# A change to a kernel

A Trainium2 kernel in raw Bass. Each change is traced through the code before it is run; then its result is given, and at the end why.

## The inputs

From the reference program:

~~~python
D_MODEL = 1024
BATCH = 1
SEQ = 256
DEPTH = 1
D_FF = 2816
HEAD_DIM = 64
NSA_HEADS = 8
NSA_KV_GROUPS = 2
NSA_HPG = NSA_HEADS // NSA_KV_GROUPS
CMP_BLOCK = 32
CMP_STRIDE = 16
CMP_HIDDEN = 256
SEL_BLOCK = 64
SEL_TOP_N = 16
SEL_Q_BLOCK = 64
WINDOW = 512
WIN_Q_BLOCK = 128
FOX_HEADS = 8
FOX_Q_BLOCK = 128
MEM_LEN = 256
MEM_HEADS = 4
MEM_HEAD_DIM = D_MODEL // MEM_HEADS
NUM_BUCKETS = 32
MAX_DISTANCE = 128
RMS_EPS = 1e-6
NEG_INF = -1e30
FORCE_BONUS = 1e4
NSA_Q = NSA_HEADS * HEAD_DIM
NSA_KV = NSA_KV_GROUPS * HEAD_DIM
FOX_W = FOX_HEADS * HEAD_DIM
IN_SPLITS = (NSA_Q, NSA_KV, NSA_KV, NSA_KV, NSA_KV, NSA_KV, NSA_KV, 3 * NSA_HEADS,
             FOX_W, FOX_W, FOX_W, FOX_HEADS, D_MODEL, D_MODEL)
IN_WIDTH = NSA_Q + 6 * NSA_KV + 3 * NSA_HEADS + 3 * FOX_W + FOX_HEADS + 2 * D_MODEL
DEPTH_2 = 2
N_A_LAYERS = DEPTH_2 // 2
N_B_LAYERS = DEPTH_2 - N_A_LAYERS
RWKV_HEADS = D_MODEL // HEAD_DIM
GN_EPS = 64e-5
N_Q_HEADS = D_MODEL // HEAD_DIM
N_KV_HEADS = 2
def setup_inputs(seed=0):
    out = dict(first_inputs(seed))
    for name, value in second_inputs(seed + 1).items():
        if name != "x":
            out[name + "_2"] = value
    return out
def setup_inputs(seed=0):
    import zlib
    import numpy as np
    out = dict(_drawn_inputs(seed))
    spreads = {}
    factors = {'ffn1_norm': 4.266,
     'mix_norm': 4.044,
     'cmp_pos_k': 4.257,
     'mem_q_norm': 8.0,
     'mem_kv_norm': 8.0,
     'ffn2_norm': 5.422,
     'ln_mix_2': 2.677,
     'a_w1_2': 8.0,
     'a_w2_2': 8.0,
     'a_gn_g_2': 5.337,
     'a_gn_b_2': 4.672,
     'kv_norm_2': 8.0,
     'k_gain_2': 8.0,
     'b_q_gain_2': 8.0,
     'b_sinks_2': 45.44}
    for name, (base, spread) in spreads.items():
        noise = np.random.default_rng([zlib.crc32(name.encode()), seed]).standard_normal(out[name].shape)
        drawn = base * np.exp(spread * noise) if base else spread * noise
        out[name] = __import__('jax').numpy.asarray(drawn.astype(out[name].dtype))
    for name, factor in factors.items():
        out[name] = (out[name] * factor).astype(out[name].dtype)
    return out
~~~

## The kernel

This version passes the check below. Parts that the changes do not touch are left out, as marked.

~~~python
from contextlib import ExitStack
import itertools
import numpy as np
import concourse.bass as bass
from concourse import mybir
P = 128
SEQ = 256
TT = SEQ // P
D = 1024
KC = D // P
HD = 64
D_FF = 2816
# ... lines 13 to 52 left out
FIRST = {}
_at = 0
for _name, _n in SECTIONS:
    FIRST[_name] = _at
    _at += _n
TILES = _at
RAW = [FIRST[name] + n for name, count in (("cmp0", 2), ("cmp1", 2), ("lora_a", 1), ("lora_g", 1), ("v", 4)) for n in range(count)]
# ... lines 60 to 73 left out
    out, at = {}, 0
# ... lines 75 to 84 left out
    def one(self, n=1):
        self.total += n
        return self.handle, n
    def at(self, k):
        assert self.base + k > 0
        return self.handle, self.base + k
# ... lines 91 to 107 left out
def build(nc, a, out):
    ctx = ExitStack()
    with ctx:
# ... lines 111 to 113 left out
        def sig(name):
            if name not in signals:
                signals[name] = Signal(ctx.enter_context(nc.semaphore(name)))
            return signals[name]
        def sb(stack, name, shape, dtype=F32, place=None):
            start = -(-(SBUF_END - nc.sbuf_bytes_remaining) // 32) * 32
            if place is not None and (place - start) % LINE:
                pad = (place - start) % LINE
                stack.enter_context(nc.sbuf_tensor(f"{name}_pad{nc.next_id()}", [P, pad // 4], F32))
# ... lines 123 to 128 left out
        def pair(stack, name, shape, place=AT_MOVING):
# ... lines 130 to 133 left out
        e.sig, e.sb, e.stage, e.pair, e.over = sig, sb, stage, pair, over
# ... lines 135 to 147 left out
        e.ps = ctx.enter_context(nc.psum_tensor("ps", [P, 8, 512], F32))
# ... lines 149 to 152 left out
        e.tile_done = Signal(ctx.enter_context(nc.semaphore("tile_done")))
# ... lines 154 to 175 left out
def feed(e, sp, upto):
    last = min(TILES, upto + RING)
    while e.issued < last:
        g = e.issued
        former = g - RING
        if former in RAW:
            multiplied(e, sp, former)
        elif former >= 0:
            sp.wait_ge(e.tile_lo.handle, 2 * place_in_cut(former) + 2)
        sp.dma_start(e.ring[:, g % RING, :], e.a.stream[g]).then_inc(e.loaded[g % RING].handle, 16)
        e.issued += 1
def multiplied(e, eng, g, half=1):
    eng.wait_ge(e.tile_done.handle, 2 * g + half + 1)
# ... lines 189 to 191 left out
    tile, before = CUT[n // 2], n - SPLIT
# ... lines 193 to 198 left out
def heads_after(e, act, done):
    while may_split(e.hi_issued, done):
        n = e.hi_issued
        tile, before = CUT[n // 2], n - SPLIT
        if n % 2 == 0:
            act.wait_ge(e.loaded[tile % RING].handle, 16 * (tile // RING + 1))
        if before >= 0:
            multiplied(e, act, CUT[before // 2], before % 2)
# ... lines 207 to 218 left out
def tile_after(e, eng, g):
    split_before(e, eng, g + 1)
    multiplied(e, eng, g)
# ... lines 222 to 227 left out
def arrived_raw(e, pe, g):
    pe.wait_ge(e.loaded[g % RING].handle, 16 * (g // RING + 1))
    return e.ring[:, g % RING, :]
# ... lines 231 to 244 left out
def span(n, width):
    return slice(n * width, (n + 1) * width)
def col_to_T(e, pe, g, src, bank, arrives=None, between=None):
    for m in range(2):
# ... lines 249 to 254 left out
        mm.then_inc(*e.tile_done.one())
        if between and m == 0:
            between()
def half_col_to_T(e, pe, g, half, src, bank):
    w = chunks_of(arrived(e, pe, g, half))
    for k in range(KC):
        mm = product(pe, e.ps[:, bank, span(half, SEQ)], cut(w, ALL, k, ALL), cut(src, ALL, k, ALL), k == 0, k == KC - 1)
    mm.then_inc(*e.tile_done.one())
def col_to_natural(e, pe, g, src, bank):
# ... lines 264 to 270 left out
    mm.then_inc(*e.tile_done.one(2))
def row_to_T(e, pe, g, src, k0, first, last, bank=4):
# ... lines 273 to 275 left out
    if last:
# ... lines 277 to 282 left out
        mm.then_inc(*e.tile_done.one(2))
        return
    for k in range(2):
# ... lines 286 to 288 left out
        mm.then_inc(*e.tile_done.one())
def split_scaled(e, act, dve, factor, dst, tmp, whole=None):
    turned, scaled, headed = e.sig("x_turned"), e.sig("x_scaled"), e.sig("x_hi_ready")
# ... lines 292 to 299 left out
    for n in range(5):
        if n < 4:
            dve.wait_ge(*turned.at(n + 1))
# ... lines 303 to 332 left out
def add_to_residual(e, dve, b, scale, last_tile, bank=4):
    if b < 3:
        dve.wait_ge(*e.sig("acc_ready").since(b + 1))
    else:
        multiplied(e, dve, last_tile)
# ... lines 338 to 383 left out
def first_to_T(e, pe, g, src, bank):
# ... lines 385 to 390 left out
    mm.then_inc(*e.tile_done.one(2))
# ... lines 392 to 415 left out
        mm = pe.matmul(e.ps[:, bank, span(t, P)], e.norm[:, 2, t:t + 1].to_broadcast([P, P]), const(e, "ident"),
                       start=True, stop=True)
# ... lines 418 to 425 left out
def ffn_stage(e, section, width, gated, scale, outs):
# ... lines 427 to 430 left out
    g0 = FIRST[section]
    depth = 3
    act_done, whole_ready, hi_ready, hidden_ready, scaled, chain = (
        e.sig(x) for x in ("gate_ready", "hidden_whole_ready", "hidden_hi_ready", "hidden_ready", "gate_scaled", "dve_step"))
# ... lines 435 to 443 left out
    with Open(nc) as block, ExitStack() as stack:
# ... lines 445 to 450 left out
        def _(sp):
            feed(e, sp, g0 + per * steps)
# ... lines 453 to 510 left out
        def _(dve):
# ... lines 512 to 519 left out
            for j in range(steps):
                both = whole[:, j % 2, :]
                if gated:
                    rests_before(e, dve, up_tile(j, 0) + 1)
                    multiplied(e, dve, up_tile(j, 0))
# ... lines 525 to 543 left out
                if j >= depth:
                    multiplied(e, dve, down_tile(j - depth))
# ... lines 546 to 572 left out
def out_stage(e, section, src, outs, beside=None, ready=None, needs=(1, 2, 3, 4)):
    e.stage()
    g0 = FIRST[section]
    with Open(e.nc) as block:
        @block.sync
        def _(sp):
            feed(e, sp, g0 + 4)
# ... lines 580 to 608 left out
def load_stage(e):
# ... lines 610 to 614 left out
    with Open(nc) as block:
        mark_tail(e)
        @block.sync
        def _(sp):
# ... lines 619 to 625 left out
            feed(e, sp, 2 - RING)
# ... lines 627 to 629 left out
            feed(e, sp, 0)
# ... lines 631 to 663 left out
def attention_stage(e, units, follows, fillers=(), hT=None, beside=None, tail=None):
# ... lines 665 to 667 left out
    (scores_ready, max_ready, sums_ready, weights_ready, turned, copied, values_ready, stored, filled,
# ... lines 669 to 675 left out
    with (Open(nc) if tail else nc.Block()) as block, ExitStack() as stack:
# ... lines 677 to 687 left out
        if last_tile >= 0:
            @block.sync
            def _(sp):
                feed(e, sp, last_tile + 1)
        @block.tensor
        def _(pe):
            for step in range(n + 3):
# ... lines 695 to 705 left out
                if 0 <= u < n:
                    blocks = units[u].keys // P
                    pe.wait_ge(*weights_ready.at(u + 1))
                    if u >= 1:
                        pe.wait_ge(*copied.at(u))
# ... lines 711 to 715 left out
                    tr.then_inc(*turned.one())
                u = step - 3
                if 0 <= u < n:
                    pe.wait_ge(*copied.at(u + 1))
# ... lines 720 to 738 left out
        def _(act):
            for step in range(n + 2):
                if beside:
                    beside.first_scalar(act, step)
                if 1 <= step <= len(fillers):
                    g, half, dst = fillers[step - 1]
                    multiplied(e, act, g, half)
                    act.activation(dst, e.ps[:, 7, span(half, SEQ)], ACT.Copy).then_inc(*filled.one())
                u = step - 2
                if u >= 0:
                    act.wait_ge(*turned.at(u + 1))
# ... lines 750 to 753 left out
                    act.activation(pT[:, u % 2, 0:width], src, ACT.Copy).then_inc(*copied.one())
# ... lines 755 to 767 left out
        def _(dve):
            link = Chain(dve, dve_chain)
            for step in range(n + 3):
                if beside:
                    beside.first_vector(dve, step)
                if step < n:
                    dve.wait_ge(*scores_ready.at(step + 1))
                    if step >= DEPTH:
                        dve.wait_ge(*turned.at(step - DEPTH + 1))
# ... lines 777 to 813 left out
def mixer_section(e):
    nc = e.nc
    with ExitStack() as stack:
# ... lines 817 to 832 left out
        turned = e.over("y_turned", m.ab, [P, 2, KC, SEQ], F32R)
        m.y = turned[:, 0], turned[:, 1]
# ... lines 835 to 839 left out
        attention_stage(e, [nsa_unit(e, m, t, i) for t in range(TT) for i in range(HPG)]
                        + [fox_unit(e, m, t, j) for t in range(TT) for j in range(2)], FIRST["up"],
                        fillers=[(FIRST["gates"] + n - 1, half, m.ab[:, 2 * n + 2 + half, :])
# ... lines 843 to 857 left out
class BiasRow:
    def __init__(self, e, stack):
# ... lines 860 to 863 left out
        self.loaded, self.stored, self.table_done, self.copied = (
# ... lines 865 to 872 left out
    def vector(self, dve, bank):
        dve.wait_ge(*self.table_done.at(1))
        dve.tensor_copy(self.row[:, :], self.e.ps[0:HEADS, bank, :]).then_inc(*self.copied.one())
    def store(self, act):
        act.wait_ge(*self.copied.at(1))
# ... lines 878 to 882 left out
def mixer_front(e, m):
    e.stage()
    nc = e.nc
    g, gf = FIRST["mix"], FIRST["gate_first"]
    raw_tiles = FIRST["cmp0"], FIRST["cmp1"]
    gates_from = [gf, FIRST["gate_next"], FIRST["gates"], FIRST["gates"] + 1]
# ... lines 889 to 891 left out
    evacuated = [e.sig("act_evacuated"), e.sig("dve_evacuated")]
# ... lines 893 to 909 left out
    turned = {1: (m.q[:, 0:2, :], s), 2: (m.q[:, 2:4, :], s), 3: (m.ksw[:, :, :], 1.0), 5: (m.qf[:, 0:2, :], s),
# ... lines 911 to 915 left out
    with Open(nc) as block, ExitStack() as stack:
# ... lines 917 to 926 left out
        def _(sp):
            bias.sync(sp)
            feed(e, sp, g + 9)
            sp.wait_ge(*summed.at(1))
            sp.dma_start(e.forget_dram, m.forget[0:HEADS, 4, :]).then_inc(*forget_stored.one(16))
            feed(e, sp, g + 10)
# ... lines 933 to 935 left out
            feed(e, sp, gates_from[FILLERS] + 1)
        @block.tensor
        def _(pe):
            def gate_logits():
                pe.wait_ge(*misc_split.at(1))
                pe.wait_ge(*bias.copied.at(1))
# ... lines 942 to 980 left out
            def hidden_products(half):
                raw = [arrived_raw(e, pe, raw_tiles[half] + kind).rearrange("p (m k n) -> p m k n", m=2, k=KC)
# ... lines 983 to 988 left out
                mm.then_inc(*e.tile_done.one(4))
# ... lines 990 to 1035 left out
        def _(act):
# ... lines 1037 to 1046 left out
            for n in range(1, N):
# ... lines 1048 to 1063 left out
                if n in natural:
                    multiplied(e, act, g + n)
# ... lines 1066 to 1069 left out
            def copy_filler(n):
                if n != 1:
                    split_before(e, act, gates_from[n] + 1)
                multiplied(e, act, gates_from[n])
# ... lines 1074 to 1078 left out
            multiplied(e, act, raw_tiles[1] + 1)
# ... lines 1080 to 1094 left out
        def _(dve):
# ... lines 1096 to 1101 left out
            multiplied(e, dve, g)
# ... lines 1103 to 1109 left out
            for n in range(1, N):
# ... lines 1111 to 1134 left out
                if n in turned:
                    multiplied(e, dve, g + n)
                    dst, factor = turned[n]
# ... lines 1138 to 1275 left out
def up_stage(e, m, memory):
    e.stage()
    nc = e.nc
    g0 = FIRST["up"]
# ... lines 1280 to 1283 left out
    with Open(nc) as block:
# ... lines 1285 to 1287 left out
        def _(sp):
            sp.dma_start(memory.raw[:, :, :], e.a.mem).then_inc(*memory.loaded.one(16))
            feed(e, sp, g0 + 4)
# ... lines 1291 to 1303 left out
        def _(pe):
            for n in range(4):
                if n >= 2:
                    pe.wait_ge(*y_done.at(n - 1))
                for mt in range(2):
# ... lines 1309 to 1313 left out
                    mm.then_inc(*e.tile_done.one())
# ... lines 1315 to 1360 left out
def memory_stage(e, memory, om):
# ... lines 1362 to 1364 left out
    evacuated = [e.sig("act_evacuated"), e.sig("dve_evacuated")]
    sums, mean, root, inverse, spread, spread_copied = (
        e.sig(x) for x in ("mem_sums_done", "mem_mean_ready", "mem_root_ready", "mem_inverse_ready", "mem_scale_spread",
                           "mem_scale_ready"))
    (scores_ready, max_ready, sums_ready, weights_ready, turned, turned_copied, values_ready, headed, split, chain) = (
        e.sig(x) for x in ("scores_ready", "max_ready", "sums_ready", "weights_ready", "weights_turned", "turned_copied",
                           "values_ready", "memory_headed", "memory_split", "dve_step"))
    split.mark()
    g_k, g_q, g_v = FIRST["memk"], FIRST["memq"], FIRST["memv"]
# ... lines 1374 to 1376 left out
    with Open(nc) as block, ExitStack() as stack:
# ... lines 1378 to 1381 left out
        def _(sp):
            feed(e, sp, g_k + 12)
        @block.tensor
        def _(pe):
# ... lines 1386 to 1393 left out
            def turn(t):
                pe.wait_ge(*weights_ready.at(t + 1))
                for h in range(MEM_HEADS):
                    for kb in range(TT):
                        tr = pe.transpose(e.ps[:, 2 * t + h // 2, span(2 * (h % 2) + kb, P)], scores[t][:, h, span(kb, P)],
                                          const(e, "ident"))
                tr.then_inc(*turned.one())
# ... lines 1401 to 1425 left out
            for n in range(4):
                col_to_natural(e, pe, g_v + n, memory.T, 4 + n)
                if n in (1, 2):
                    turn(n - 1)
# ... lines 1430 to 1442 left out
        def _(act):
# ... lines 1444 to 1447 left out
            for n in range(12):
                if n == 8:
                    heads_after(e, act, 2 * g_v)
# ... lines 1451 to 1457 left out
                if 4 <= n < 8:
                    multiplied(e, act, g_k + n)
# ... lines 1460 to 1462 left out
                if n >= 8:
                    multiplied(e, act, g_k + n)
# ... lines 1465 to 1470 left out
                if n in (9, 10):
                    t = n - 9
                    act.wait_ge(*turned.at(t + 1))
# ... lines 1474 to 1482 left out
        def _(dve):
# ... lines 1484 to 1502 left out
            for n in range(12):
                if n == 8:
                    largest(0)
                    rests_after(e, dve, 2 * g_v)
# ... lines 1507 to 1510 left out
                if n < 4:
                    if n == 0:
                        dve.wait_ge(*spread_copied.at(1))
                    multiplied(e, dve, g_k + n)
# ... lines 1515 to 1528 left out
def rwkv_section(e):
    with ExitStack() as stack:
# ... lines 1531 to 1539 left out
        w.before, w.cum, w.ep = big(stack, "before", "cum", "ep")
        w.bT, w.h, w.xx = e.spare[0], e.spare[1], e.sq
        w.kmT, w.em = w.h, w.xx
        with ExitStack() as inner:
# ... lines 1544 to 1553 left out
            w.mixed_v = e.over("mixed_values", w.mixed[0], [P, KC, SEQ])
# ... lines 1555 to 1572 left out
def rwkv_norm_vector(e, w, dve):
    link = Chain(dve, e.sig("dve_step"))
    means = e.ps[:, 0, 0:2 * TT].rearrange("p (t w) -> p w t", w=2)
    dve.tensor_tensor(w.gain[:, :], small(e, "final_norm"), small(e, "ln_mix0"), ALU.mult)
    dve.tensor_scalar(w.keep[:, :], small(e, "mu")[:, 0:KC], -1.0, 1.0, ALU.mult, ALU.add)
    dve.wait_ge(*e.sig("sums_done").at(1))
    link.done(dve.tensor_scalar(e.norm[:, 5, :], means[:, 0], RMS_EPS, RMS_EPS * RMS_EPS, ALU.mult, ALU.add))
    dve.tensor_scalar(e.norm[:, 0, :], means[:, 0], RMS_EPS, None, ALU.add)
    dve.tensor_tensor(e.norm[:, 1, :], means[:, 1], e.norm[:, 5, :], ALU.add).then_inc(*e.sig("mean_ready").one())
    dve.wait_ge(*e.sig("root_ready").at(1))
# ... lines 1583 to 1589 stand in the diff
    (xx_ready, xs_ready, headed, split, evacuated, lora_in, lora_hidden, lora_out, lora_copied, tail_loaded) = (
        e.sig(x) for x in ("token_shift_ready", "xs_ready", "x_hi_ready", "mixed_ready", "act_evacuated",
                           "lora_in_done", "lora_hidden_ready", "lora_out_done", "lora_out_copied", "load0"))
    (cum_ready, exps, squared, sums_done, root, inv_ready, spread, rk_ready, weights_ready, bonus_done, spread_read) = (
        e.sig(x) for x in (
            "cum_ready", "decays_ready", "kk_squared", "kk_sums_done", "root_ready", "kk_inverse_ready",
            "kk_inverse_spread", "rk_ready", "bonus_weights_ready", "bonus_done", "x_scaled"))
    ones, restarts, scale_in, scale_out = (e.sig(x) for x in ("ones_ready", "restarts_ready", "state_scale_in",
                                                              "state_scale_ready"))
# ... lines 1599 to 1602 left out
    first = [FIRST["r"], FIRST["k"]]
    g_a, g_g = FIRST["lora_a"], FIRST["lora_g"]
# ... lines 1605 to 1611 left out
    xs = {R: w.gT, K: w.bT, V: w.mixed_v, GW: w.ep, GA: w.cum, GG: channels(flat(w.v[:, :, :]))}
# ... lines 1613 to 1622 left out
    with nc.Block() as block:
        @block.sync
        def _(sp):
            sp.dma_start(g2_tail, e.a.g2_tail).then_inc(*tail_loaded.one(16))
            feed(e, sp, g_g)
# ... lines 1628 to 1634 left out
        def _(dve):
            h, xx = w.h, w.xx
            link = Chain(dve, e.sig("dve_step"))
            def mix(n, chunks=range(KC)):
                for k in chunks:
# ... lines 1640 to 1683 left out
            for i in range(4):
# ... lines 1685 to 1691 left out
                if i == 3:
                    multiplied(e, dve, first[R] + 3)
# ... lines 1694 to 1741 left out
            multiplied(e, dve, first[K] + 3)
# ... lines 1743 to 1758 left out
        def _(pe):
            rwkv_norm_tensor(e, w, pe)
            keep_busy(e, pe, 20, 7)
            def lora_a_in():
                weights = arrived_raw(e, pe, g_a)[:, 0:D].rearrange("p (k n) -> p k n", k=KC)
                pe.wait_ge(*xs_ready.at(6))
                for k in range(KC):
                    pe.matmul(e.ps[0:64, 4, 0:SEQ], weights[:, k, 0:64], xs[GW][:, k, :], start=(k == 0), stop=(k == KC - 1))
                    mm = pe.matmul(e.ps[64:P, 5, 0:SEQ], weights[:, k, 64:P], xs[GA][:, k, :],
                                   start=(k == 0), stop=(k == KC - 1))
                mm.then_inc(*lora_in.one())
            def lora_a_out():
                weights = arrived_raw(e, pe, g_a)[:, D:2 * D]
                pe.wait_ge(*lora_hidden.at(2))
                for b in range(4):
                    pe.wait_ge(*evacuated.at(b + 1))
                    for m in range(2):
                        at, to = span(2 * b + m, P), span(m, SEQ)
                        pe.matmul(e.ps[:, b, to], weights[0:64, at], hid_a[0:64, :], start=True, stop=True)
                        mm = pe.matmul(e.ps[:, 4 + b, to], weights[64:P, at], hid_a[64:P, :], start=True, stop=True)
                    if b < 3:
                        mm.then_inc(*lora_out.one())
                mm.then_inc(*e.tile_done.one(2))
            gate_tail = small(e, "g1_tail").rearrange("p (k n) -> p k n", k=KC)
            def lora_g_tail(chunks):
                for k in chunks:
# ... lines 1785 to 1787 left out
            def lora_g_in():
                weights = arrived_raw(e, pe, g_g)[:, 0:D].rearrange("p (k n) -> p k n", k=KC)
                for k in range(KC):
                    mm = pe.matmul(e.ps[:, 2, 0:SEQ], weights[:, k, :], xs[GG][:, k, :], start=(k == 0), stop=(k == KC - 1))
# ... lines 1792 to 1807 left out
            def first_values():
                weights = arrived_raw(e, pe, FIRST["v"]).rearrange("p (m k n) -> p m k n", m=2, k=KC)
                for t in range(TT):
                    for k in range(KC):
                        mm = pe.matmul(e.ps[:, VALUE_BANK, span(t, 256)].rearrange("p (m n) -> p m n", m=2),
                                       xs[V][:, k, span(t, P)], weights[:, :, k, :], start=k == 0, stop=k == KC - 1)
# ... lines 1814 to 1821 left out
            mm.then_inc(*e.tile_done.one(2))
# ... lines 1823 to 1844 left out
        def _(act):
# ... lines 1846 to 1849 left out
            def lora_bank(dst, bias, n):
                if n % 4 < 3:
                    act.wait_ge(*lora_out.at(n % 4 + 1))
                else:
                    multiplied(e, act, g_a)
# ... lines 1855 to 1861 left out
            heads_after(e, act, 2 * FIRST["r"])
# ... lines 1863 to 1873 left out
            for i in range(4):
# ... lines 1875 to 1881 left out
                multiplied(e, act, first[R] + i)
# ... lines 1883 to 1887 left out
            for i in range(4):
# ... lines 1889 to 1897 left out
                multiplied(e, act, first[K] + i)
# ... lines 1899 to 1925 left out
def rwkv_views(w):
# ... lines 1927 to 1930 left out
    v.turned = flat(w.ep).rearrange("p (s n) -> p s n", s=UNITS)
# ... lines 1932 to 1940 left out
def rwkv_inverses(e, w):
# ... lines 1942 to 1944 left out
    (diag_done, diag_read, gram_done, gram_copied, solved, cleared, emptied, turned, copied, t16_placed, a16_placed,
# ... lines 1946 to 1955 left out
    upper = lambda q: slice(q * BLK, q * BLK + BLK // 2)
    units = lambda g: span(g, UNITS // 2)
    kept = lambda n: w.block[:, n, :].unsqueeze(1).to_broadcast([P, UNITS // 2, BLK])
    ident = const(e, "ident")
    blocks = lambda bank, q: e.ps[q, bank, :].rearrange("p (s n) -> p s n", s=UNITS // 2)
    place = lambda s: (s // (2 * PAIRS), s % (2 * PAIRS) // PAIRS, s % PAIRS)
    quad = lambda i, par: 4 * (i // 2) + 2 * par + i % 2
    low, high = slice(0, BLK // 2), slice(BLK // 2, BLK)
    lora_out, gate_copied, bonus_done, reads_ready, values_copied = (e.sig(x) for x in (
# ... lines 1965 to 1971 stand in the diff
        gu, diag = (e.sb(stack, f"diagonal_{x}", [P, UNITS, BLK]) for x in ("upper", "plain"))
        gd, t16, step = v.gram[:, :, 0:BLK], v.n.rearrange("p j i -> p (j i)").rearrange("p (s n) -> p s n", s=UNITS), v.step
        t32 = gu
        @block.sync
        def _(sp):
            feed(e, sp, g_v + 4)
        @block.gpsimd
        def _(pool):
            flat = v.inv.rearrange("p j i -> p (j i)")
            pool.memset(flat, 0.0).then_inc(*cleared.one())
            pool.wait_ge(*cleared.at(1))
            pool.memset(flat[:, 0:BLK * BLK:BLK + 1], 1.0).then_inc(*unit_placed.one())
            pool.wait_ge(*solved.at(1))
            pool.memset(step.rearrange("p s n -> p (s n)"), 0.0).then_inc(*emptied.one())
            pool.wait_ge(*bonus_done.at(1))
            pool.wait_ge(*reads_ready.at(2))
            pool.memset(v.turned[0:BLK, :, BLK:2 * BLK], 0.0)
            pool.memset(v.full.rearrange("p s n -> p (s n)"), 0.0).then_inc(*cleared.one())
        @block.tensor
        def _(pe):
# ... lines 1992 to 1995 left out
            def gram(i):
                for k in range(4):
                    for par in range(2):
                        b, ar = operands(4 * quad(i, par) + k, slice(0, P), slice(0, P))
                        mm = pe.matmul(e.ps[:, quad_bank[i][par], span(k, P)], b, ar, start=True, stop=True)
                mm.then_inc(*gram_done.one())
            for g in range(2):
# ... lines 2003 to 2009 left out
                if g == 1:
                    pe.wait_ge(*values_copied.at(1))
# ... lines 2012 to 2015 left out
            def gate_out():
                weights = arrived_raw(e, pe, g_g)[:, D:2 * D]
                pe.wait_ge(*gram_copied.at(4))
                for m in range(2):
                    for c in range(QS):
                        pe.matmul(e.ps[:, gate_banks[c], span(m, SEQ)], g2_tail[rows(c), span(m, P)], hid_t[rows(c), :],
                                  start=(m == 0), stop=False)
                for b in range(4):
                    for m in range(2):
                        mm = pe.matmul(e.ps[:, gate_banks[b], span(m, SEQ)], weights[:, span(2 * b + m, P)], hid_g, start=False,
                                       stop=(m == 1))
                    if b < 3:
                        mm.then_inc(*lora_out.one())
                mm.then_inc(*e.tile_done.one(4))
# ... lines 2030 to 2037 stand in the diff
                            if t == TT - 1 and k == KC - 1:
                                mm.then_inc(*e.tile_done.one(2))
                            yield
            def bonus():
                pe.wait_ge(*gram_copied.at(8))
                pe.wait_ge(*reads_ready.at(1))
                for t in range(TT):
                    for pair in range(PAIRS):
# ... lines 2046 to 2049 left out
            def turn(n):
                src, half = (w.bT, w.kmT)[n // 2], n % 2
                if n < 2:
                    pe.wait_ge(*gram_copied.at(8))
                else:
                    pe.wait_ge(*copied.at(n - 1))
                    pe.wait_ge(*reads_ready.at(3))
                for k in range(4):
                    tr = pe.transpose(e.ps[:, 6 + half, span(k, P)], src[:, 4 * half + k, 0:P], ident)
                tr.then_inc(*turned.one())
            value = values()
            def fill(n):
                for _ in itertools.islice(value, n):
                    pass
            gate_out()
            fill(8)
            bonus()
            turn(0)
            turn(1)
            pe.wait_ge(*t16_placed.at(1))
            pe.wait_ge(*values_copied.at(2))
            for g in range(2):
# ... lines 2072 to 2076 left out
                fill(3)
            pe.wait_ge(*a16_placed.at(1))
            for g in range(2):
# ... lines 2080 to 2086 left out
                fill(3)
            for g in range(2):
# ... lines 2089 to 2096 left out
                fill(3)
            for g in range(2):
# ... lines 2099 to 2106 left out
                fill(2)
            turn(2)
            turn(3)
            def wide(g, k):
                s = 8 * g + k
                return pe.matmul(e.ps[rows(2, 2), g, span(k, 2 * BLK)], v.gram[rows(0, 2), s, rows(2, 2)],
                                 v.turned[rows(0, 2), s, :], start=True, stop=True)
            def last(g, k):
                s = 8 * g + k
                return pe.matmul(e.ps[rows(0, 2), g, span(k, 2 * BLK)], v.wide[rows(2, 2), s, :],
                                 v.full[rows(2, 2), s, rows(2, 2)], start=True, stop=True)
            pe.wait_ge(*cleared.at(2))
            pe.wait_ge(*t11_placed.at(1))
            for g in range(6):
                if g in (0, 2):
# ... lines 2122 to 2128 stand in the diff
                for k in range(8):
                    if g < 4:
                        first = wide(g, k)
                    if g >= 2:
                        second = last(g - 2, k)
                if g < 4:
                    first.then_inc(*wide_done.one())
                if g >= 2:
                    second.then_inc(*last_done.one())
# ... lines 2138 to 2150 left out
        def _(dve):
# ... lines 2152 to 2195 left out
            copy(v.turned[rows(0), :, 0:BLK], t32[rows(0), :, :])
            copy(v.turned[rows(1), :, BLK:2 * BLK], t32[rows(1), :, :]).then_inc(*t11_placed.one())
            for g in range(2):
                dve.wait_ge(*cross_done.at(g + 1))
                copy(v.turned[rows(1), units(g), 0:BLK], blocks(2 + g, rows(1))).then_inc(*cross_copied_b.one())
# ... lines 2201 to 2206 left out
        def _(act):
            copy = lambda dst, src: act.activation(dst, src, ACT.Copy)
            def value_copy(i):
                if i == 0:
                    act.wait_ge(*first_valued.since(1))
                else:
                    multiplied(e, act, g_v + i)
                copy(w.v[:, :, i * 256:(i + 1) * 256],
                     e.ps[:, value_banks[i], :].rearrange("p (t n) -> p t n", t=TT)).then_inc(*values_copied.one())
            value_copy(0)
            for i in range(4):
                act.wait_ge(*gram_done.at(i + 1))
                for par in range(2):
                    copy(v.gram[:, span(quad(i, par), 4), BLK:P],
                         e.ps[:, quad_bank[i][par], :].rearrange("p (s n) -> p s n", s=4)[:, :, BLK:P]).then_inc(*gram_copied.one())
            def turned_copy(n):
                act.wait_ge(*turned.at(n + 1))
                copy((v.b_nat, v.k_nat)[n // 2][:, span(n % 2, 512)], e.ps[:, 6 + n % 2, :]).then_inc(*copied.one())
            for b in range(4):
                if b < 3:
                    act.wait_ge(*lora_out.at(b + 1))
                else:
                    multiplied(e, act, g_g)
                copy(w.gT[:, two(b), :].rearrange("p m n -> p (m n)"), e.ps[:, gate_banks[b], :]).then_inc(*gate_copied.one())
            act.wait_ge(*bonus_done.at(1))
            copy(w.bonus[:, :, :].rearrange("p t h -> p (t h)"), e.ps[:, 1, 0:TT * RH]).then_inc(*values_copied.one())
# ... lines 2233 to 2244 left out
            value_copy(1)
# ... lines 2246 to 2253 left out
            for g in range(2):
                act.wait_ge(*cross_done.at(g + 1))
                copy(v.full[rows(0), units(g), rows(1)], blocks(2 + g, rows(0))).then_inc(*cross_copied_a.one())
            turned_copy(2)
            turned_copy(3)
            for g in (0, 2):
                wide_copy(act, copy, g)
            value_copy(2)
            for q in (0, 1):
# ... lines 2263 to 2269 stand in the diff
    base = 8
    def diagonal(m, row, rows, col, cols):
        return bass.AP(m.tensor, m.offset + row * BLK + col, [m.ap[0], [base * (BLK + 1), BLK // base], [BLK, rows], [1, cols]])
    for i in range(1, base):
        n = BLK // base
        prod = v.tmp[:, 0:n * i * i].rearrange("p (b a j) -> p b a j", b=n, a=i)
        coef = diagonal(M, 0, i, i, 1).rearrange("p b j o -> p b o j").to_broadcast([P, n, i, i])
        link.done(dve.tensor_tensor(prod, diagonal(X, 0, i, 0, i), coef, ALU.mult))
        link.done(dve.tensor_reduce(diagonal(X, 0, i, i, 1).rearrange("p b a o -> p b (a o)"), prod, AX, ALU.add))
# ... lines 2279 to 2287 left out
        for at in range(0, BLK, 2 * half):
# ... lines 2289 to 2300 left out
def rwkv_tail(e, w):
    e.stage()
    nc = e.nc
    v = rwkv_views(w)
    N = TT * PAIRS
    GRAMS, GROUP = 4, 4
    (gram_done, gram_kept, w_done, w_copied, u_done, u_copied, y_done, y_copied, z_copied, empty) = (
        e.sig(x) for x in ("gram_k_done", "gram_kept", "rhs_done", "rhs_copied", "u_done", "u_copied", "y_done", "y_copied",
                           "state_ready", "state_emptied"))
# ... lines 2310 to 2315 stand in the diff
    store = w.al[:, :, :, :].rearrange("p a m n -> p (a m n)")
    grams = store[:, 0:GRAMS * 768].rearrange("p (r c w n) -> p r c w n", r=GRAMS, c=2, w=3)
    Z = store[:, GRAMS * 768:].rearrange("p (a n) -> p a n", a=PAIRS)
    y, given, gate, dst = w.before, w.cum, w.gT, e.hT
    boost = flat(w.ep).rearrange("p (t n) -> p t n", t=TT)
    squares = flat(w.ep)[:, 0:D].rearrange("p (m n) -> p m n", m=GROUP)
    inv = flat(w.ep)[:, D:D + 2 * SEQ].rearrange("p (a n) -> p a n", a=2)
    keep = w.mask[:, :, :].rearrange("p w n -> p (w n)").unsqueeze(1).to_broadcast([P, 2, 384])
    head_back = const(e, "head_back").rearrange("p (m n) -> p m n", m=2)
# ... lines 2325 to 2330 left out
    with Open(nc) as block, ExitStack() as stack:
# ... lines 2332 to 2334 left out
        def _(sp):
            feed(e, sp, g0 + 4)
# ... lines 2337 to 2342 left out
        def _(pe):
# ... lines 2344 to 2398 left out
            def turn(b):
                pe.wait_ge(*boosted.at(1))
                if b >= 1:
                    pe.wait_ge(*given_ready.at(b))
                for i in range(2):
                    for t in range(TT):
                        tr = pe.transpose(e.ps[:, 7, span(2 * i + t, P)], boost[:, t, span(2 * b + i, P)], const(e, "ident"))
                tr.then_inc(*turned.one())
# ... lines 2407 to 2427 left out
            def spreads(h):
                pe.wait_ge(*inv_ready.at(h // 2 + 1))
                if h == 1:
                    pe.wait_ge(*gram_kept.at(16))
                elif h == 2:
                    pe.wait_ge(*normed.at(2))
                elif h == 3:
                    pe.wait_ge(*centred.at(3))
                for j in range(2):
# ... lines 2437 to 2453 stand in the diff
                    sums(0)
                if n in (15, 16):
                    spreads(n - 15)
                if n == 17:
                    centre(2)
            centre(3)
            mark_tail(e)
            def half_tile(i, k, between=None):
                if k == 0:
# ... lines 2463 to 2469 left out
                mm.then_inc(*e.tile_done.one())
# ... lines 2471 to 2480 left out
        def _(act):
            copy = lambda dst, src: act.activation(dst, src, ACT.Copy)
            def centre(h):
                act.wait_ge(*centre_done.at(h + 1))
                if h == 0:
                    act.wait_ge(*turned.at(4))
# ... lines 2487 to 2498 left out
            heads_after(e, act, 2 * g0)
            for n in range(1, N + 3):
                if n - 1 < N:
                    act.wait_ge(*w_done.at(n))
                    if n - 1 >= 2:
                        act.wait_ge(*u_done.at(n - 2))
                    copy(rhs[:, both(n - 1)], e.ps[:, 4, 0:P]).then_inc(*w_copied.one())
                if 0 <= n - 2 < N:
                    act.wait_ge(*u_done.at(n - 1))
# ... lines 2508 to 2513 stand in the diff
                    if not t:
                        for par in range(2):
                            x = act.activation(Z[head(par), pair, head(par)], e.ps[head(par), 6, P + par * HD:P + (par + 1) * HD],
                                               ACT.Copy, scale=w.zscale[head(par), 3, pair, 0:1])
                        x.then_inc(*z_copied.one())
                    copy(y[:, pair, span(t, P)], e.ps[:, 6, 0:P]).then_inc(*y_copied.one())
                if n in (10, 11):
                    centre(n - 10)
                if n == 13:
# ... lines 2523 to 2537 left out
        def _(dve):
# ... lines 2539 to 2554 left out
                dve.tensor_tensor(y[:, two(h), :], y[:, two(h), :], given[:, two(h), :], ALU.add).then_inc(*normed.one())
            def rests(h):
                dve.wait_ge(*headed.at(h + 1))
                dve.tensor_tensor(dst[1][:, two(h), :], y[:, two(h), :], dst[0][:, two(h), :].bitcast(F32),
                                  ALU.subtract).then_inc(*split.one())
            for n in range(N):
                dve.wait_ge(*gram_done.at(n + 1))
                if n >= GRAMS:
                    dve.wait_ge(*y_done.at(n - GRAMS + 1))
# ... lines 2564 to 2582 stand in the diff
                if n == 9:
                    rests_after(e, dve, 2 * g0)
                if 10 <= n < 14:
                    for k in (2 * n - 20, 2 * n - 19):
                        dve.scalar_tensor_tensor(out=e.x[:, k, :], in0=e.x[:, k, :], scalar=small(e, "final_norm")[:, k:k + 1],
                                                 in1=w.first_scale[:, :], op0=ALU.mult, op1=ALU.mult)
                if n == 13:
                    variance(0)
                if n == 14:
# ... lines 2592 to 2609 left out
def swa_section(e, kvT):
    with ExitStack() as stack:
# ... lines 2612 to 2621 left out
        attention_stage(e, [swa_unit(e, s, t, j) for t in range(TT) for j in range(4)], FIRST["wo2"], beside=last, tail=SlidingOutput(e, s))
        swa_output(e, s)
class SlidingOutput:
    def __init__(self, e, s):
        self.e, self.o, self.stored = e, s.o, e.sig("values_stored")
    def half_tile(self, pe, i, k):
        e = self.e
        pe.wait_ge(*self.stored.since(5 + i))
        w = arrived(e, pe, FIRST["wo2"] + i, k)
# ... lines 2631 to 2633 left out
        mm.then_inc(*e.tile_done.one())
    def tensor(self, pe, n):
        self.half_tile(pe, n // 2, n % 2)
def swa_output(e, s):
    e.stage()
    g0 = FIRST["wo2"]
# ... lines 2640 to 2642 left out
    with Open(e.nc) as block:
        @block.sync
        def _(sp):
            feed(e, sp, g0 + 4)
# ... lines 2647 to 2662 left out
def swa_projections(e, s, kvT):
    e.stage()
    g_kv, g_q = FIRST["kv"], FIRST["wq"]
    all_squared = e.sig("squared").since(4)
    names = ("values_copied", "qk_squared", "qk_sums_done", "qk_mean_ready", "qk_root_ready", "qk_inverse_ready",
# ... lines 2668 to 2682 left out
    def copied(act, n):
# ... lines 2684 to 2724 left out
        for at, pair in enumerate((PAIRS,) if n == KEYS else (2 * n, 2 * n + 1)):
# ... lines 2726 to 2729 left out
    with Open(e.nc) as block:
        @block.sync
        def _(sp):
            feed(e, sp, g_kv)
            multiplied(e, sp, g_kv - 1)
            sp.dma_start(s.sinks[:, :], e.a.rows[:, slice(*ROWS_AT["sinks"])]).then_inc(*sinks_loaded.one(16))
            feed(e, sp, g_q + 4)
            sp.wait_ge(*sinks_loaded.at(16))
        @block.tensor
        def _(pe):
# ... lines 2740 to 2746 left out
            mm.then_inc(*e.tile_done.one(2))
# ... lines 2748 to 2765 left out
        def _(act):
            heads_after(e, act, 2 * (g_kv + 1))
            scales.scalar(act)
            copied(act, KEYS)
# ... lines 2770 to 2772 left out
            for n in range(4):
# ... lines 2774 to 2778 left out
                multiplied(e, act, g_q + n)
                copied(act, n)
# ... lines 2781 to 2856 left out
    for at in range(0, len(columns), 256):
        yield w[:, columns[at:at + 256]].reshape(KC, P, 2, P).transpose(1, 2, 0, 3).reshape(P, TILE)
def row_tiles(w):
    for at in range(0, w.shape[0], 256):
# ... lines 2861 to 2883 left out
    at, start = {}, 0
# ... lines 2885 to 2887 left out
        at[name] = np.arange(start, start + width)
# ... lines 2889 to 2974 left out
def turned(v):
    return v.reshape(SEQ, KC, P).transpose(2, 1, 0)
def kernel(**inputs):
# ... lines 2978 to 2982 left out
    arrays = {
        "x": turned(i["x"][0]), "mem": turned(i["mem"][0]), "stream": stream, "small": lay_out_small(i, misc),
# ... lines 2985 to 2999 left out
~~~

## The check

Each version is built for the chip and then run in the instruction-level simulator with its race detector on. The run must end, and the outputs must be finite and agree with the reference within bounds. A version can fail by a data race, a semaphore race, a deadlock, NaN or inf, wrong values, a read of memory that it has not written, or a refusal by the build. The simulator fills memory that was never written with NaN and refuses most reads of bytes that still belong to an earlier tile.

## Change 1, to the kernel above

~~~diff
--- before.py
+++ after.py
@@ -1583,7 +1583,7 @@
     dve.reciprocal(e.norm[:, 4:6, :], e.norm[:, 2:4, :]).then_inc(*e.sig("inverse_root_ready").one())
     rests_after(e, dve, 2 * FIRST["r"] - 1)
     dve.wait_ge(*e.sig("scale_spread").at(1))
-VALUE_BANK = 3
+VALUE_BANK, LAST_VALUE_BANK = 3, 7
 def rwkv_projections(e, w):
     e.stage()
     nc = e.nc
@@ -1965,7 +1965,7 @@
         "lora_out_done", "lora_out_copied", "bonus_done", "rk_ready", "act_evacuated"))
     unit_placed, first_valued = e.sig("ones_ready"), e.sig("first_values_done")
     g_g, g_v = FIRST["lora_g"], FIRST["v"]
-    gate_banks, value_banks, quad_bank = (2, 4, 3, 5), (VALUE_BANK, 4, 5, 4), ((2, 4), (3, 5), (6, 0), (7, 1))
+    gate_banks, value_banks, quad_bank = (2, 4, 3, 5), (VALUE_BANK, 4, 5, LAST_VALUE_BANK), ((2, 4), (3, 5), (6, 0), (7, 1))
     hid_g, hid_t, g2_tail = (w.gate_hidden[:, n] for n in range(3))
     w.kT = w.rk[:, 1]
     with nc.Block() as block, ExitStack() as stack:
@@ -2030,8 +2030,8 @@
             def values():
                 for i, bank in list(enumerate(value_banks))[1:]:
                     weights = arrived_raw(e, pe, g_v + i).rearrange("p (m k n) -> p m k n", m=2, k=KC)
-                    pe.wait_ge(*(gate_copied.at(2), gate_copied.at(4), values_copied.at(3))[i - 1])
-                    for t in range(TT):
+                    pe.wait_ge(*(gate_copied.at(2), gate_copied.at(4), copied.at(4))[i - 1])
+                    for t in range(TT if i < 3 else TT - 1):
                         for k in range(KC):
                             mm = pe.matmul(e.ps[:, bank, span(t, 256)].rearrange("p (m n) -> p m n", m=2),
                                            w.mixed_v[:, k, span(t, P)], weights[:, :, k, :], start=k == 0, stop=k == KC - 1)
@@ -2122,7 +2122,7 @@
                     pe.wait_ge(*cross_copied_b.at(g + 2))
                     pe.wait_ge(*cross_copied_a.at(g // 2 + 1))
                 if g >= 1:
-                    fill(4)
+                    fill(2)
                 if g >= 2:
                     pe.wait_ge(*wide_copied[g % 2].at((g - 2) // 2 + 1))
                     pe.wait_ge(*a32_placed.at(1))
@@ -2263,7 +2263,6 @@
                 copy(v.full[rows(q), :, rows(q)], diag[rows(q), :, :])
             for g in (0, 2):
                 last_copy(act, copy, g)
-            value_copy(3)
 def solve_blocks(link, v):
     dve = link.eng
     X, M = v.inv, v.n
@@ -2310,6 +2309,7 @@
     (boosted, turned, given_ready, centre_done, centred, summed, var_ready, root, inv_ready, spread, normed, headed, split) = (
         e.sig(x) for x in ("bonus_done", "x_turned", "x_scaled", "centre_done", "y_centred", "squares_summed", "mean_ready",
                            "root_ready", "inverse_root_ready", "scale_spread", "x_normed", "hidden_hi_ready", "mixed_ready"))
+    values_copied = e.sig("act_evacuated")
     g0 = FIRST["wo"]
     outs = [("ln_mlp0", e.hT)]
     flat = lambda b: b[:, :, :].rearrange("p m n -> p (m n)")
@@ -2437,17 +2437,28 @@
                     mm = pe.matmul(e.ps[:, spread_bank[h], span(j, SEQ)], head_back[quarter(h), j, :], inv[quarter(h), 1, :],
                                    start=True, stop=True)
                 mm.then_inc(*spread.one())
+            def last_values(chunks):
+                weights = arrived_raw(e, pe, FIRST["v"] + 3).rearrange("p (m k n) -> p m k n", m=2, k=KC)
+                for k in chunks:
+                    mm = pe.matmul(e.ps[:, LAST_VALUE_BANK, span(1, 256)].rearrange("p (m n) -> p m n", m=2),
+                                   w.mixed_v[:, k, span(1, P)], weights[:, :, k, :], start=k == 0, stop=k == KC - 1)
+                if k == KC - 1:
+                    mm.then_inc(*e.tile_done.one(2))
             for n in range(N + 3):
                 if n < N:
                     gram(n)
+                if n == 1:
+                    last_values(range(4))
                 if 0 <= n - 1 < N:
                     right_side(n - 1)
+                if n == 2:
+                    last_values(range(4, KC))
                 if 0 <= n - 2 < N:
                     solve(n - 2)
                 if 0 <= n - 3:
                     finish(n - 3)
-                if 3 <= n < 7:
-                    turn(n - 3)
+                if 4 <= n < 8:
+                    turn(n - 4)
                 if n in (9, 11):
                     centre((n - 9) // 2)
                 if n == 12:
@@ -2508,6 +2519,10 @@
                     if n - 2 >= 2:
                         act.wait_ge(*y_done.at(n - 3))
                     copy(u[:, both(n - 2)], e.ps[:, 5, 0:P]).then_inc(*u_copied.one())
+                if n == 2:
+                    multiplied(e, act, FIRST["v"] + 3)
+                    copy(w.v[:, :, 768:1024], e.ps[:, LAST_VALUE_BANK, :].rearrange("p (t n) -> p t n",
+                                                                                    t=TT)).then_inc(*values_copied.one())
                 if 0 <= n - 3:
                     t, pair = place(n - 3)
                     act.wait_ge(*y_done.at(n - 2))
@@ -2564,19 +2579,20 @@
                 b = 2 * (n % 2)
                 dve.tensor_tensor(grams[:, n % GRAMS].rearrange("p c w n -> p c (w n)").bitcast(I32),
                                   e.ps[:, b:b + 2, 0:384].bitcast(I32), keep, ALU.bitwise_and).then_inc(*gram_kept.one())
-                if n == 0:
+                if n == 2:
+                    dve.wait_ge(*values_copied.at(1))
                     dve.tensor_tensor(flat(w.ep).rearrange("p (h d) -> p h d", d=HD), heads_of_v(w),
                                       w.bonus[:, :, :].rearrange("p t h -> p (t h)").unsqueeze(2).to_broadcast([P, TT * RH, HD]),
                                       ALU.mult).then_inc(*boosted.one())
-                if 4 <= n < 8:
-                    dve.wait_ge(*turned.at(n - 3))
+                if 5 <= n < 9:
+                    dve.wait_ge(*turned.at(n - 4))
                     for i in range(2):
-                        pair = 2 * (n - 4) + i
+                        pair = 2 * (n - 5) + i
                         x = dve.scalar_tensor_tensor(out=given[:, pair, :], in0=e.ps[:, 7, span(i, SEQ)],
                                                      scalar=small(e, "gn_b")[:, pair:pair + 1], in1=gate[:, pair, :],
                                                      op0=ALU.add, op1=ALU.mult)
                     x.then_inc(*given_ready.one())
-                if n == 8:
+                if n == 9:
                     dve.wait_ge(*given_ready.at(4))
                     link.done(dve.tensor_tensor(gate[:, :, :], gate[:, :, :], small(e, "gn_g").unsqueeze(2).to_broadcast(
                         [P, KC, SEQ]), ALU.mult))
~~~

### Trace

**Step 1. The diff, hunk by hunk.**
- H1 adds `LAST_VALUE_BANK = 7`.
- H2 sets `value_banks` to (3, 4, 5, 7).
- H3 changes `values()`: tile v+3 waits `copied.at(4)`, and only t=0 runs here.
- H4 changes `fill(4)` to `fill(2)` in the wide loop.
- H5 removes Activation's `value_copy(3)` from the inverses block.
- H6 binds `values_copied` ("act_evacuated") in `rwkv_tail`.
- H7 adds `last_values` for t=1, split over n=1 and n=2, with `tile_done` +2. The turns move to n=4..7.
- H8 adds Activation's copy of bank 7 into `w.v[:, :, 768:1024]` at n=2.
- H9 moves the Vector boost to n=2 behind `values_copied.at(1)`, the given part to n=5..8 and the gate product to n=9.

**Step 2. Does the generator issue all its products?** Its yields are 16 (v+1) + 16 (v+2) + 8 (v+3, t=0) = 40. The fills are 8, then 2×3 + 2×3 + 2×3 + 2×2 = 22, which makes 30. The loop g=1..5 then adds 5×2 = 10, for a total of 40. Yield 40 comes after product 40, so the t=0 half is complete. The condition `t == TT - 1 and k == KC - 1` is never true for i=3 now, so v+3 makes no `tile_done` increment in this block.

**Step 3. Is bank 7 free at product 33?** That product falls in `fill(2)` at g=2. Before it, Tensor waits `copied.at(4)`, which Activation raises in `turned_copy(3)`, the read of bank 7. `turn(3)` was issued earlier on Tensor, and Activation reaches `turned_copy(3)` before any `wide_copy`, so the wait has no cycle. The loop writes `wide` to banks 0..3 and `last` to banks 0..3, so bank 7 stays clear.

**Step 4. Does the second half destroy the first?** In the tail, k=0 has start=True on columns 256:512 of bank 7. The Trainium skill's PSUM page says such a start clears the written bits of the bank and leaves the data. The t=0 group is finished by then, so its values survive. Between k=3 and k=4 come `right_side(0)`, the rest of n=1, `gram(2)` and `right_side(1)`. The printed consumers read bank 4 for the right side and banks 0..3 for grams, so no printed line restarts bank 7.

**Step 5. Tail handshakes.** Tensor ends `last_values` at n=2 with +2 on `tile_done`. Activation at n=2 first waits `w_done.at(2)` and `u_done.at(1)`. Tensor's `solve(0)` follows `last_values` directly and needs only `w_copied` from Activation's n=1. Then `multiplied(e, act, FIRST["v"] + 3)` is met and the copy raises `values_copied`. Vector at n=2 has already raised `gram_kept` for 3, so `gram(3)` and `gram(4)` are not starved. `turn(0)` at n=4 waits `boosted.at(1)`, which comes after the copy, so its write to bank 7 is ordered after Activation's read. `given_ready` reaches 4 at n=8, ahead of the wait at n=9. Seen on their own, the tail's orders close.

**Step 6. Operands in the tail.** `w.mixed_v` and the ring slot of v+3 are now read one stage later. Whether a left-out line of the tail overwrites `w.mixed[0]` cannot be seen. The ring slot is held by `feed`, which waits for a raw tile's `multiplied` before it reuses the slot. That raises a question: which block runs that wait?

**Step 7. Who waits for tile v+3?** `feed` issues tiles while `e.issued < last`, with `last = min(TILES, upto + RING)`. For each g whose `former = g - RING` is in `RAW`, SP runs `multiplied(e, sp, former)`, that is `tile_done >= 2 * former + 2`. `RAW` includes ("v", 4), so v+3 is in it.

The inverses block still has `feed(e, sp, g_v + 4)`. The last tile it issues is g = g_v + 3 + RING, so former = g_v + 3. `TILES` would cut this off only if fewer than RING tiles followed v. After it come at least wo, a feed-forward section, kv, wq and wo2, many more than a ring of 8 KiB-per-partition slots can hold. The previous call, `feed(e, sp, g_g)`, stopped at g_g + RING, so this tile was not issued earlier.

SP in the inverses block therefore waits for `tile_done >= 2 * (g_v + 3) + 2`. Before the change, `values()` made that increment in the same block.

**Step 8. What count does that block reach?** `gate_out` adds 4, for g_g and v+0, giving 2·(g_v+1). Tiles v+1 and v+2 add 2 each, giving 2·(g_v+3). SP needs 2·(g_v+3)+2. The missing 2 come only from `last_values` in the tail, on Tensor.

**Step 9. Must SP leave the inverses block before Tensor enters the tail?** The inverses use `nc.Block()`, while other stages use `Open(nc)`; `attention_stage` picks `Open(nc) if tail else nc.Block()`. The code of the exit is not printed.

The former tail shows what was relied on. Vector's boost at n=0 read `heads_of_v(w)`, including columns 768:1024 written by Activation's closing `value_copy(3)`. Its only printed wait in the tail was `gram_done.at(1)`. The stack's `diagonal_*` buffers are also released at that point. This fits a block exit that joins the engines.

With that join, Tensor arrives and waits for SP, while SP waits for an increment that Tensor makes only after the join. No other line raises `tile_done` there. This closes a cycle on every schedule.

**Step 10. And without a full join?** SP would simply stall until the tail's n=2. Activation's `heads_after(e, act, 2 * g0)` waits for loaded wo tiles before its loop, and one of those loads may sit behind SP's wait, depending on RING. That case stays open.

**Step 11. Weighing.** Product counts, the bank 7 order, the written bits and the tail's signals all hold. The prefetch line was left at `g_v + 4` although v+3 now completes one block later. The forecast is a hang at the end of the inverses block, certain if the block joins SP. The remaining doubt lies in the unprinted block exit.

Verdict before the run: it deadlocks (chance of passing: 14 in 100).

### Result

The version deadlocked.

~~~text
DeadlockException: Deadlock detected!
simulate(): machine quiescent with 5 timeline(s) still parked — deadlock:
  Core 0: PL waits for SP, SP waits for PE, PE waits for PL.
  Core 0: PL is stuck at I-10555 (EventSemaphore, just before kernel.py:2340): barrier_Pool_Activation_PE_DVE_SP_gather (Sem96) is 3 and must be >= 4. SP I-10552 (Drain, just before kernel.py:185) would add 1, but comes 2 instructions after I-9561, where SP is stuck.
  Core 0: SP is stuck at I-9561 (DMACopy, kernel.py:185): tile_done (Sem107) is 252 and must be >= 254. PE I-10596 (Matmult, kernel.py:2443) would add 2, but comes 25 instructions after I-10549, where PE is stuck; 147 more instructions would add to it.
  Core 0: PE is stuck at I-10549 (EventSemaphore, just before kernel.py:2354): barrier_Pool_Activation_PE_DVE_SP_release (Sem97) is 0 and must be >= 1. PL I-10556 (EventSemaphore, just before kernel.py:2340) would add 4, but comes 1 instruction after I-10555, where PL is stuck.
  Core 0: ACT is stuck at I-10547 (EventSemaphore, just before kernel.py:207): barrier_Pool_Activation_PE_DVE_SP_release (Sem97) is 0 and must be >= 1. PL I-10556 (EventSemaphore, just before kernel.py:2340) would add 4, but comes 1 instruction after I-10555, where PL is stuck.
  Core 0: DVE is stuck at I-10551 (EventSemaphore, just before kernel.py:2580): barrier_Pool_Activation_PE_DVE_SP_release (Sem97) is 0 and must be >= 1. PL I-10556 (EventSemaphore, just before kernel.py:2340) would add 4, but comes 1 instruction after I-10555, where PL is stuck.
~~~

## Trying a fix

Steps 7 to 9 found it. SP stands in `feed(e, sp, g_v + 4)` with `tile_done` at 252 of 254; PE's I-10596, the `last_values` increment, lies behind the block's barrier. The inverses block must prefetch only as far as tile v+2 frees a slot; the tail's `feed` issues the rest.

~~~diff
--- before.py
+++ after.py
@@ -1975,5 +1975,5 @@
         @block.sync
         def _(sp):
-            feed(e, sp, g_v + 4)
+            feed(e, sp, g_v + 3)
         @block.gpsimd
         def _(pool):
~~~

With `g_v + 3` the last former tile is v+2, whose wait is for 252, the count that this block reaches. The tail's `feed(e, sp, g0 + 4)` then waits for 254, which PE raises there. New risks are that Activation's `heads_after` needs the postponed load before n=2, or that an unprinted tail line overwrites `w.mixed_v`. Both look unlikely, but the deadlock kept the tail from being tested. Chance of passing: 80 in 100.

The patched version passed the check.

The pass confirms that stopping the prefetch at v+2 lets SP reach the barrier, and that the tail as changed runs to its end; neither risk in the forecast showed, and both rested on left-out lines. The patch was not run on a chip. It cures the fault and keeps every other line of the change. It gives up issuing one tile's load inside the inverses block. Keeping v+3's second half in that block would undo part of the change.

## Why change 1 failed

The rule is that a wait ahead of a block's closing barrier needs its increment ahead of that barrier too, where the waiting engine and the one that makes the increment both take part in the barrier; it comes from the message and the code. Before the change, `values()` ran both halves of v+3 and made the increment inside the block. A chip would hang as well, since these are real semaphore waits and the Trainium skill's page on debugging hangs lists unsatisfiable waits as a cause.

The trace in hindsight. The forecast was right, and steps 7 to 9 decided it.

Recounted, these hold: 40 yields against fills of 8 + 22 + 10, product 33 as the first of v+3, and `given_ready` at 4 at n=8.

Step 9 inferred the unprinted exit of `nc.Block()`. The gather and release semaphores confirm a join of all five engines between the two blocks, though not which unprinted line emits it, so step 10's case without a join falls away. Step 7 guessed that enough tiles follow for `TILES` not to cut the prefetch; SP's stall confirms that.

Step 5 leaned on the left-out bodies of `gram` and `solve`, and step 6 left `w.mixed_v` open. The patched version keeps that code and passed the simulator, which does not settle those orders on a chip.

To carry over. When a product and its completion increment move past a block's closing barrier, recount every wait on that semaphore left before the barrier, including those hidden in a prefetch helper that guards the reuse of ring slots.
